# A change to a kernel

A Trainium2 kernel in Tile. Each change is traced through the code before it is run; then its result is given, and at the end why.

## The inputs

From the reference program:

~~~python
D_MODEL = 1024
BATCH = 1
SEQ = 256
DEPTH = 2
CHUNK = 64
Q_BLOCK = 128
D_MIX = D_MODEL
LRU_WIDTH = D_MIX // 2
LRU_BLOCKS = 8
LRU_BLOCK_W = LRU_WIDTH // LRU_BLOCKS
CONV_W = 4
RG_C = 8.0
ATTN_WIDTH = D_MIX - LRU_WIDTH
DIFF_HEADS = 4
DIFF_VDIM = ATTN_WIDTH // DIFF_HEADS
DIFF_DH = DIFF_VDIM // 2
ROPE_THETA = 10000.0
D_IN = 2 * LRU_WIDTH + 3 * ATTN_WIDTH
D_FF = 3 * D_MODEL
N_EXPERTS = 8
TOP_K = 2
N_DENSE = (DEPTH + 1) // 2
N_MOE = DEPTH // 2
EPS = 1e-6
MAX_OFFSET_CHUNKS = 64
kernel_name = 'hybrid_rglru_diffattn_moe_adaln'
~~~

The reference program's inputs, by name, type and shape:

~~~text
x: float32 [1, 256, 1024]
c: float32 [1, 1024]
positions: int32 [1, 256]
ada_w: float32 [2, 1024, 6144]
ada_b: float32 [2, 6144]
ln1_g: float32 [2, 1024]
ln2_g: float32 [2, 1024]
w_in: float32 [2, 1024, 2560]
conv_w: float32 [2, 4, 512]
conv_b: float32 [2, 512]
gate_a_w: float32 [2, 8, 64, 64]
gate_a_b: float32 [2, 512]
gate_x_w: float32 [2, 8, 64, 64]
gate_x_b: float32 [2, 512]
lru_lambda: float32 [2, 512]
lam_q1: float32 [2, 64]
lam_k1: float32 [2, 64]
lam_q2: float32 [2, 64]
lam_k2: float32 [2, 64]
subln_g: float32 [2, 128]
w_out: float32 [2, 1024, 1024]
ffn_w_gate: float32 [1, 1024, 3072]
ffn_w_up: float32 [1, 1024, 3072]
ffn_w_down: float32 [1, 3072, 1024]
moe_router: float32 [1, 1024, 8]
moe_w_gate: float32 [1, 8, 1024, 3072]
moe_w_up: float32 [1, 8, 1024, 3072]
moe_w_down: float32 [1, 8, 3072, 1024]
final_g: float32 [1024]
~~~

## The kernel

This version passes the check below. Parts that the changes do not touch are left out, as marked.

~~~python
import math
from contextlib import ExitStack
import numpy as np
import concourse.bass as bass
import concourse.tile as tile
from concourse import mybir
F32 = mybir.dt.float32
F32R = mybir.dt.float32r
I32 = mybir.dt.int32
U32 = mybir.dt.uint32
AF = mybir.ActivationFunctionType
ALU = mybir.AluOpType
AX = mybir.AxisListType
PSUM = bass.MemoryType.PSUM
P = 128
D = 1024
S = 256
NT = S // P
NK = D // P
L = 2
H = 4
# ... lines 22 to 31 left out
AHEAD = 3
C_ID, C_TRI, C_IOTA, C_SEL, C_INV = 0, 128, 256, 384, 388
C_N = 392
Q_LN1, Q_LN2, Q_CW, Q_CB, Q_BA, Q_BX, Q_LAM, Q_SUB, Q_N = 0, 8, 16, 32, 36, 40, 44, 48, 49
class Kernel:
    def __init__(self, ctx, tc, a):
        self.ctx, self.tc, self.nc, self.a = ctx, tc, tc.nc, a
        ctx.enter_context(tc.manual_schedule())
        self.const = ctx.enter_context(tc.tile_pool(name="const", bufs=1))
        self.rawp = ctx.enter_context(tc.tile_pool(name="rawp", bufs=RAW_BUFS))
        self.whp = ctx.enter_context(tc.tile_pool(name="whp", bufs=SPLIT_BUFS))
        self.wlp = ctx.enter_context(tc.tile_pool(name="wlp", bufs=SPLIT_BUFS))
        self.small = ctx.enter_context(tc.tile_pool(name="small", bufs=2))
# ... lines 45 to 48 left out
        self.ready = []
        self.later = []
        self.dbg = {}
    def want(self, ap):
        self.stream.append([ap, None])
# ... lines 54 to 59 left out
        t = pool.tile([P, 4096], F32, tag="raw", name="raw")
        self.nc.sync.dma_start(t, ap)
        return t
    def split_next(self):
        nc = self.nc
        c, h = divmod(self.spos * PIECE, 4096)
        self.spos += 1
        if h == 0:
            self.stream[c][1] = self.raw_chunk(self.stream[c][0])
        raw = self.stream[c][1][:, h:h + PIECE]
        wh = self.whp.tile([P, PIECE], F32R, tag="wh", name="wh")
        wl = self.wlp.tile([P, PIECE], F32R, tag="wl", name="wl")
        nc.scalar.activation(wh, raw, AF.Copy)
        nc.vector.tensor_tensor(wl, raw, wh.bitcast(F32), op=ALU.subtract)
        for q in range(0, PIECE, 1024):
            self.ready.append((wh[:, q:q + 1024], wl[:, q:q + 1024]))
    def quarter(self, n):
        self.tick()
        self.refill()
        return [w.rearrange("p (a b) -> p a b", a=n) for w in self.ready.pop(0)]
    def refill(self):
        while len(self.ready) < 1 + AHEAD and self.spos * PIECE < 4096 * len(self.stream):
            self.split_next()
    def after(self, n, fn):
        self.later.append([n, fn])
# ... lines 85 to 91 left out
    def flush(self):
        while self.later:
            self.tick()
    def mm3(self, out, xh, xl, wh, wl, start, stop, w_stationary=False):
        mm = self.nc.tensor.matmul
        if w_stationary:
            mm(out, lhsT=wh, rhs=xh, start=start, stop=False)
            mm(out, lhsT=wh, rhs=xl, start=False, stop=False)
            mm(out, lhsT=wl, rhs=xh, start=False, stop=stop)
        else:
            mm(out, lhsT=xh, rhs=wh, start=start, stop=False)
            mm(out, lhsT=xh, rhs=wl, start=False, stop=False)
            mm(out, lhsT=xl, rhs=wh, start=False, stop=stop)
    def setup(self, tmp):
        nc, a, const = self.nc, self.a, self.const
        cst = const.tile([P, C_N], F32, name="cst")
        par = const.tile([P, L, Q_N], F32, name="par")
        ccol = const.tile([P, NK], F32, name="ccol")
        self.x = const.tile([P, NT, D], F32, name="x")
        pos = tmp.tile([P, S + NT], I32, name="pos")
        lam = tmp.tile([P, L, 4, 64], F32, name="lam")
# ... lines 113 to 127 stand in the diff
        self.sel = cst[:, C_SEL:C_SEL + 4]
        inv = cst[:, C_INV:C_INV + 1]
        self.par = par
        self.ones = const.tile([P, P], F32, name="ones")
        nc.gpsimd.memset(self.ones, 1.0)
        self.csil = self.pre.tile([P, NK], F32, name="csil")
        nc.scalar.activation(self.csil, ccol, AF.Silu)
        yield
        posf = tmp.tile([P, S + NT], F32, tag="posf", name="posf")
        nc.vector.tensor_copy(posf, pos)
        ang = tmp.tile([P, S], F32, tag="ang", name="ang")
        nc.vector.tensor_scalar(ang, posf[:, :S], inv, None, op0=ALU.mult)
        magic = 12582912.0
        self.sincos = self.pre.tile([P, 2, S], F32, name="sincos")
        for i in range(2):
            n = tmp.tile([P, S], F32, tag="nturn", name="nturn")
            nc.vector.tensor_scalar(n, ang, 1.0 / (2 * math.pi), 0.25 * i, op0=ALU.mult, op1=ALU.add)
            nc.vector.tensor_scalar(n, n, magic, None, op0=ALU.add)
            nc.vector.tensor_scalar(n, n, magic, None, op0=ALU.subtract)
            r = tmp.tile([P, S], F32, tag="rang", name="rang")
            c1 = 6.28125
            c2 = float(np.float32(round((2 * math.pi - c1) * 2 ** 20) / 2 ** 20))
# ... lines 150 to 157 left out
        chi = tmp.tile([P, S + NT], I32, tag="chi", name="chi")
        nc.vector.tensor_scalar(chi, pos, 6, None, op0=ALU.arith_shift_right)
        chf = tmp.tile([P, S + NT], F32, tag="chf", name="chf")
        nc.vector.tensor_copy(chf, chi)
        self.mask = self.pre.tile([P, NT, S], F32, name="mask")
        for t in range(NT):
            nc.vector.tensor_scalar(self.mask[:, t, :], chf[:, :S], chf[:, S + t:S + t + 1], -3e38,
                                    op0=ALU.is_gt, op1=ALU.mult)
        self.nlam = const.tile([P, L], F32, name="nlam")
        pr = tmp.tile([P, L, 2, 64], F32, tag="pr", name="pr")
        nc.vector.tensor_tensor(pr, lam[:, :, 0:4:2, :], lam[:, :, 1:4:2, :], op=ALU.mult)
        dots = tmp.tile([P, L, 2], F32, tag="dots", name="dots")
# ... lines 170 to 175 left out
        sp = tmp.tile([P, L, 4], F32, tag="sp", name="sp")
        ab = tmp.tile([P, L, 4], F32, tag="ab", name="ab")
        nc.scalar.activation(ab, lamr, AF.Abs)
        u = tmp.tile([P, L, 4], F32, tag="spu", name="spu")
        nc.scalar.activation(u, ab, AF.Exp, scale=-1.0)
        den = tmp.tile([P, L, 4], F32, tag="spd", name="spd")
        nc.vector.tensor_scalar(den, u, 2.0, None, op0=ALU.add)
        nc.vector.reciprocal(den, den)
        z = tmp.tile([P, L, 4], F32, tag="spz", name="spz")
        nc.vector.tensor_tensor(z, u, den, op=ALU.mult)
        z2 = tmp.tile([P, L, 4], F32, tag="spz2", name="spz2")
        nc.vector.tensor_tensor(z2, z, z, op=ALU.mult)
        acc = tmp.tile([P, L, 4], F32, tag="spacc", name="spacc")
        nc.vector.memset(acc, 2.0 / 17)
        for k in range(7, -1, -1):
            nc.vector.tensor_tensor(acc, acc, z2, op=ALU.mult)
            nc.vector.tensor_scalar(acc, acc, 2.0 / (2 * k + 1), None, op0=ALU.add)
        nc.vector.tensor_tensor(acc, acc, z, op=ALU.mult)
        nc.vector.tensor_scalar(sp, lamr, -1.0, 0.0, op0=ALU.mult, op1=ALU.max)
        nc.vector.tensor_tensor(sp, sp, acc, op=ALU.add)
        self.sp4 = const.tile([P, L, 4], F32, name="sp4")
        self.spm8 = const.tile([P, L, 4], F32, name="spm8")
        nc.vector.tensor_scalar(self.sp4, sp, 4.0, None, op0=ALU.mult)
        nc.vector.tensor_scalar(self.spm8, sp, -8.0, None, op0=ALU.mult)
        self.subg = const.tile([P, L], F32, name="subg")
# ... lines 201 to 214 stand in the diff
        for i in range(4):
            raw = self.ahead.pop(0) if self.ahead else self.raw_chunk(self.a["ada"][l, g, i])
            raw = raw.rearrange("p (k c) -> p k c", k=2)
            for kk in range(2):
                k = 2 * i + kk
                for j in range(4):
                    nc.tensor.matmul(ps[32 * j:32 * j + 32, :], lhsT=self.csil[:, k:k + 1].to_broadcast([P, 32]),
                                     rhs=raw[:, kk, j * 512:(j + 1) * 512], start=(k == 0), stop=(k == NK - 1))
                yield
        nc.vector.tensor_tensor(row, ps, row, op=ALU.add)
        yield
    def mod_cols(self, row, w, name):
        nc = self.nc
        cp = self.psum.tile([P, 4, 4], F32, tag="tr", name="colps")
        for q in range(4):
            nc.tensor.matmul(cp[:, q, :], lhsT=row[:, q * P:(q + 1) * P], rhs=self.sel, start=True, stop=True)
        cols = self.small.tile([P, 2, 4], F32, tag=name, name=name, bufs=1)
        nc.vector.tensor_copy(cols, cp[:, :, 2 * w:2 * w + 2].rearrange("p q j -> p j q"))
        return cols.rearrange("p j q -> p (j q)")
    def mod_rows(self, out, row, w):
        nc = self.nc
        for jj in range(2):
            gp = self.psum.tile([P, 512], F32, tag="row", name="rowps")
            nc.tensor.matmul(gp, lhsT=self.sel[:, 2 * w + jj:2 * w + jj + 1].to_broadcast([P, P]), rhs=row, start=True, stop=True)
            nc.scalar.activation(out[:, jj * 512:(jj + 1) * 512], gp, AF.Copy)
    def rsqrt(self, ss, n, cnt, name):
# ... lines 241 to 248 left out
        for _ in range(3):
# ... lines 250 to 253 left out
    def rstd(self, wide):
        nc = self.nc
        ss = self.small.tile([P, NT], F32, tag="ss", name="ss")
        for t in range(NT):
            nc.scalar.activation(wide("junk"), self.x[:, t, :], AF.Square, accum_out=ss[:, t:t + 1])
        return self.rsqrt(ss, D, NT, "rn")
    def normed(self, wide):
        nc = self.nc
        r = self.rstd(wide)
        xn = [wide("xn") for _ in range(NT)]
        for t in range(NT):
            nc.vector.tensor_scalar(xn[t], self.x[:, t, :], r[:, t:t + 1], None, op0=ALU.mult)
        return xn
    def wide(self, name):
        return self.pre.tile([P, D], F32, tag="xn", name=name, bufs=2)
    def flipped(self, xn):
        out = []
        for b in range(0, NK, 2):
            ps = self.psum.tile([P, 2, S], F32, tag="h", name="hps")
            for i in range(2):
                for t in range(NT):
                    self.nc.tensor.transpose(ps[:, i, t * P:(t + 1) * P], xn[t][:, (b + i) * P:(b + i + 1) * P],
                                             self.ident)
            out.append(ps)
# ... lines 278 to 284 stand in the diff
            ps = flipped[b // 2]
            hf = self.wide("hf")[:, :2 * S].rearrange("p (a b) -> p a b", a=2)
            for i in range(2):
# ... lines 288 to 293 stand in the diff
        if act:
            nc.scalar.activation(hi, src, AF.Copy)
        else:
            nc.vector.tensor_copy(hi, src)
        nc.vector.tensor_tensor(lo, src, hi.bitcast(F32), op=ALU.subtract)
    def gain(self, lng, sc, name):
        g = self.small.tile([P, NK], F32, tag=name, name=name, bufs=1)
        self.nc.vector.scalar_tensor_tensor(g, sc, 1.0, lng, op0=ALU.add, op1=ALU.mult)
        return g
    def proj_T(self, hh, hl, done):
        for half in range(2):
            ps = self.psum.tile([P, 2, S], F32, tag="z", name="zps")
            for m in range(2):
                wh, wl = self.quarter(NK)
                for k in range(NK):
                    self.mm3(ps[:, m, :], hh[:, k, :], hl[:, k, :], wh[:, k, :], wl[:, k, :],
                             k == 0, k == NK - 1, w_stationary=True)
                if m:
                    done(half, ps)
                yield
    def columns(self, ps, xh, xl):
        for g in range(4):
            wh, wl = self.quarter(2)
            for t in range(len(ps)):
                ts = slice(t * P, (t + 1) * P)
                for kk in range(2):
                    k = 2 * g + kk
                    self.mm3(ps[t], xh[:, k, ts], xl[:, k, ts], wh[:, kk, :], wl[:, kk, :], k == 0, k == NK - 1)
    def rows_of(self, ps, xh, xl, first, last):
        for b in range(4):
            wh, wl = self.quarter(2)
            for t in range(len(ps)):
                ts = slice(t * P, (t + 1) * P)
                for n in range(2):
                    self.mm3(ps[t][n], xh[:, b, ts], xl[:, b, ts], wh[:, n, :], wl[:, n, :],
                             first and b == 0, last and b == 3)
    def rope(self, za, zb, name):
# ... lines 331 to 343 stand in the diff
        return out
    def lru_conv(self, l, g, zps):
        nc, par = self.nc, self.par
        if g == 0:
            self.xr = self.work.tile([P, 4, S + 3], F32, tag="sm", name="xr", bufs=2)
            self.xc = self.work.tile([P, 4, S], F32, tag="xc", name="xc")
            nc.gpsimd.memset(self.xr[:, :, 0:3], 0.0)
        xr, xc = self.xr, self.xc
        nc.scalar.activation(xr[:, 2 * g:2 * g + 2, 3:], zps, AF.Copy)
        for i in (2 * g, 2 * g + 1):
            w = par[:, l, Q_CW + 4 * i:Q_CW + 4 * i + 4]
            nc.scalar.activation(xc[:, i, :], zps[:, i % 2, :], AF.Identity, scale=w[:, 3:4],
                                 bias=par[:, l, Q_CB + i:Q_CB + i + 1])
        for i in (2 * g, 2 * g + 1):
            w = par[:, l, Q_CW + 4 * i:Q_CW + 4 * i + 4]
            for j in range(3):
                nc.vector.scalar_tensor_tensor(xc[:, i, :], xr[:, i, j:j + S], w[:, j:j + 1], xc[:, i, :],
                                               op0=ALU.mult, op1=ALU.add)
    def lru_gates(self, l):
        nc = self.nc
        self.gates = []
        for which, qb in ((0, Q_BA), (1, Q_BX)):
            gt = self.work.tile([P, 4, S], F32, tag=f"gate{which}", name=f"gate{which}")
            for g in range(2):
                ps = self.psum.tile([P, 2, S], F32, tag="s", name="gps")
                for m in range(2):
                    i = 2 * g + m
                    nc.tensor.matmul(ps[:, m, :], lhsT=self.gw[:, which * 4 + i, :], rhs=self.xc[:, i, :],
                                     start=True, stop=True)
                for m in range(2):
                    i = 2 * g + m
                    nc.scalar.activation(gt[:, i, :], ps[:, m, :], AF.Sigmoid,
                                         bias=self.par[:, l, qb + i:qb + i + 1])
            self.gates.append(gt)
    def lru_decay(self, l):
        nc = self.nc
        r, ig = self.gates
        th = self.wide("th").rearrange("p (a b) -> p a b", a=4)
        a0 = self.wide("a0").rearrange("p (a b) -> p a b", a=4)
        self.th, self.a0 = th, a0
        for i in range(4):
            nc.scalar.activation(th[:, i, :], r[:, i, :], AF.Tanh, scale=self.sp4[:, l, i:i + 1])
            nc.scalar.activation(a0[:, i, :], r[:, i, :], AF.Exp, scale=self.spm8[:, l, i:i + 1])
        nc.vector.tensor_tensor(ig, ig, self.xc, op=ALU.mult)
        nc.vector.scalar_tensor_tensor(th, a0, 1.0, th, op0=ALU.add, op1=ALU.mult)
        nc.vector.tensor_scalar(a0, th, -1.0, 1.0, op0=ALU.mult, op1=ALU.add)
        nc.vector.scalar_tensor_tensor(th, th, 2.0, th, op0=ALU.subtract, op1=ALU.mult)
    def lru_scan(self):
        nc = self.nc
        r, ig = self.gates
        nc.scalar.activation(self.th, self.th, AF.Sqrt, scale=-1.0)
        nc.vector.tensor_tensor(ig, ig, self.th, op=ALU.mult)
        for i in range(4):
            nc.vector.tensor_tensor_scan(r[:, i, :], self.a0[:, i, :], ig[:, i, :], 0.0, op0=ALU.mult,
                                         op1=ALU.add)
# ... lines 399 to 405 stand in the diff
        nc = self.nc
        hs = self.gates[0][:, 2 * g:2 * g + 2, :]
        nc.vector.tensor_tensor(hs, hs, self.gy[g], op=ALU.mult)
        self.cut(hi[:, 2 * g:2 * g + 2, :], lo[:, 2 * g:2 * g + 2, :], hs)
    def softmax(self, l, qr, kr, hp, t):
        nc = self.nc
        s = self.work.tile([P, 4, S + 3], F32, tag="sm", name="sm", bufs=2)[:, :, 0:S]
        s = s.rearrange("p (c g) k -> p c g k", c=2)
        for c in range(2):
            ps = self.psum.tile([P, 2, S], F32, tag="s", name="sps")
            rows = slice(32 * (2 * hp + c), 32 * (2 * hp + c) + 32)
            for g in range(2):
                for b in range(2):
                    nc.tensor.matmul(ps[:, g, :], lhsT=qr[rows, b, g, t * P:(t + 1) * P], rhs=kr[rows, b, g, :],
                                     start=(b == 0), stop=(b == 1))
            nc.vector.scalar_tensor_tensor(s[:, c], ps, SCALE, self.mask[:, t:t + 1, :].to_broadcast([P, 2, S]),
                                           op0=ALU.mult, op1=ALU.add)
        mx = self.small.tile([P, 2, 2], F32, tag="mx", name="mx")
        nc.vector.tensor_reduce(mx, s, axis=AX.X, op=ALU.max, negate=True)
        sm = self.small.tile([P, 2, 2], F32, tag="sums", name="sums")
        for c in range(2):
            for g in range(2):
                nc.scalar.activation(s[:, c, g, :], s[:, c, g, :], AF.Exp, bias=mx[:, c, g:g + 1],
                                     accum_out=sm[:, c, g:g + 1])
        rc = self.small.tile([P, 2, 2], F32, tag="rc", name="rc")
        nc.vector.reciprocal(rc, sm)
        nc.vector.tensor_scalar(rc[:, 1], rc[:, 1], self.nlam[:, l:l + 1], None, op0=ALU.mult)
        for g in range(2):
            nc.scalar.activation(s[:, 1, g, :], s[:, 1, g, :], AF.Copy, scale=rc[:, 1, g:g + 1])
            nc.vector.scalar_tensor_tensor(s[:, 0, g, :], s[:, 0, g, :], rc[:, 0, g:g + 1], s[:, 1, g, :],
                                           op0=ALU.mult, op1=ALU.add)
        return s[:, 0]
    def attend(self, hp, s, v, ops):
        nc = self.nc
        tp = self.psum.tile([P, 2, NT, P], F32, tag="tr", name="pT")
        for g in range(2):
            for j in range(NT):
                nc.tensor.transpose(tp[:, g, j, :], s[:, g, j * P:(j + 1) * P], self.ident)
        pT = self.work.tile([P, 2, NT, P], F32, tag="pT", name="pTs")
        nc.scalar.activation(pT, tp, AF.Copy)
        for g in range(2):
            h = hp + 2 * g
            for j in range(NT):
                nc.tensor.matmul(ops[:, h, :], lhsT=pT[:, g, j, :], rhs=v[:, j, h * P:(h + 1) * P],
                                 start=(j == 0), stop=(j == NT - 1))
# ... lines 451 to 461 stand in the diff
        nc = self.nc
        ts = slice(t * P, (t + 1) * P)
        tp = self.psum.tile([P, H, P], F32, tag="tr", name="oT")
        for h in range(H):
            nc.tensor.transpose(tp[:, h, :], o[:, h, :], self.ident)
# ... lines 467 to 480 stand in the diff
        nc = self.nc
        hh = self.work.tile([P, 4, nt * P], F32R, tag="fh", name="fh", bufs=2)
        hl = self.work.tile([P, 4, nt * P], F32R, tag="fl", name="fl", bufs=2)
        sg = [self.work.tile([P, 512], F32, tag="sg", name="sg", bufs=2) for t in range(nt)]
        gate = [self.psum.tile([P, 512], F32, tag="gu", name="gps") for _ in range(nt)]
        self.columns(gate, xh, xl)
        def act():
            for t in range(nt):
                nc.scalar.activation(sg[t], gate[t], AF.Silu)
        self.after(1, act)
        up = [self.psum.tile([P, 512], F32, tag="gu", name="ups") for _ in range(nt)]
        self.columns(up, xh, xl)
        def mul():
            for t in range(nt):
                nc.vector.tensor_tensor(sg[t], sg[t], up[t], op=ALU.mult)
        def flip(t):
            tp = self.psum.tile([P, 4, P], F32, tag="tr", name="hT")
            for b in range(4):
                nc.tensor.transpose(tp[:, b, :], sg[t][:, b * P:(b + 1) * P], self.ident)
            self.after(1, lambda: self.cut(hh[:, :, t * P:(t + 1) * P], hl[:, :, t * P:(t + 1) * P], tp, act=True))
        self.after(1, mul)
        for t in range(nt):
            self.after(3 + t, lambda t=t: flip(t))
        return hh, hl
    def down_unit(self, u, ps, hT):
        self.rows_of(ps, hT[0], hT[1], u == 0, u == NU - 1)
    def want_glu(self, g, u, d):
        order = []
        for i in range(NU + 1):
            if i < NU:
                order += [g[i], u[i]]
            if i > 0:
                order.append(d[i - 1])
        for ap in order:
            self.want(ap)
    def layer_mix(self, l, flipped, fill):
        nc = self.nc
        def run(n):
            for _ in range(n):
                next(fill, None)
        hh, hl = self.modulated_T(flipped, self.gain1, self.shift1)
        got = {}
        def put(name, then=None):
            def done(half, ps):
                got[name, half] = ps
                if then is not None:
                    then(half, ps)
            return done
        def roped(name):
            def then(half, ps):
                if half:
                    def fn():
                        got[name] = self.rope(got[name, 0], got[name, 1], name)
                    self.after(1, fn)
            return then
        def soft(t, hp):
# ... lines 537 to 543 stand in the diff
        for _ in self.proj_T(hh, hl, put("q", roped("q"))):
            pass
        self.gw = self.pre.tile([P, 8, P], F32, tag="gw", name="gw")
# ... lines 547 to 595 stand in the diff
        for _ in steps:
            pass
        self.shift1 = self.mod_cols(self.rows[0], 0, "shift1")
        sc = self.mod_cols(self.rows[0], 1, "scale1")
        self.gain1 = self.gain(self.par[:, l, Q_LN1:Q_LN1 + NK], sc, "gain1")
# ... lines 601 to 606 stand in the diff
        sc = self.mod_cols(self.rows[2], 0, "scale2")
        self.gain2 = self.gain(self.par[:, l, Q_LN2:Q_LN2 + NK], sc, "gain2")
        return xn
    def second_gate(self):
        self.g2 = self.const.tile([P, D], F32, tag="g2", name="g2")
        self.mod_rows(self.g2, self.rows[2], 1)
    def dense(self, flipped):
        nc = self.nc
        hh, hl = self.modulated_T(flipped, self.gain2, self.shift2)
        ps = [[self.psum.tile([P, 512], F32, tag="acc", name="dps") for _ in range(2)] for _ in range(NT)]
        hT = None
        self.second_gate()
        nc.sync.dma_start(self.rout, self.a["rout"])
        for u in range(NU):
            new = self.glu_unit(u, NT, hh, hl)
            if hT is not None:
                self.down_unit(u - 1, ps, hT)
            hT = new
        self.flush()
        self.down_unit(NU - 1, ps, hT)
        self.residual(ps, self.g2)
    def route(self, xn):
        nc, small = self.nc, self.small
        lps = [self.psum.tile([P, NE], F32, tag="gu", name="lps") for _ in range(NT)]
        for b, ps in zip(range(0, NK, 2), self.flipped(xn)):
            hf = self.work.tile([P, 2, S], F32, tag="ef", name="hf", bufs=2)
# ... lines 633 to 644 left out
        for t in range(NT):
# ... lines 646 to 656 left out
            sm = small.tile([P, 1], F32, tag="tops", name="tops")
            nc.vector.tensor_tensor(sm, e[:, 0:1], e[:, 1:2], op=ALU.add)
            nc.vector.reciprocal(sm, sm)
            nc.vector.tensor_scalar(e, e, sm, None, op0=ALU.mult)
# ... lines 661 to 667 left out
        rk = self.psum.tile([P, NT + 1, NE], F32, tag="tr", name="rk")
# ... lines 669 to 690 left out
    def gather_pair(self, e0, rank, xh, xl):
        nc, work = self.nc, self.work
# ... lines 693 to 697 left out
        for j in range(2):
            tp = self.psum.tile([P, NT, P], F32, tag="tr", name="plT")
# ... lines 700 to 702 left out
            nc.scalar.activation(pt, tp, AF.Copy)
            pts.append(pt)
            outs.append((work.tile([P, NK, P], F32R, tag="eh", name="eh", bufs=3),
                         work.tile([P, NK, P], F32R, tag="el", name="el", bufs=3)))
        self.pairs.append((outs, pts))
        for b in range(0, NK, 2):
            ps = self.psum.tile([P, 2, 2 * P], F32, tag="sc", name="gaps")
# ... lines 710 to 721 left out
    def scatter(self, e, y, pt, gate):
        nc, work = self.nc, self.work
        parts = []
        for n in range(2):
# ... lines 726 to 731 left out
            parts.append((yh, yl))
            yield
        for n in range(2):
            ns = slice(n * 512, (n + 1) * 512)
            yh, yl = parts[n]
            for t in range(NT):
                ps = self.psum.tile([P, 512], F32, tag="sc", name="scps")
# ... lines 739 to 743 left out
    def spread(self, first, every, steps):
        def fn():
# ... lines 746 to 749 left out
            self.after(every, fn)
        self.after(first, fn)
    def experts(self):
# ... lines 753 to 755 left out
        self.work = self.moe
        xn = self.normed(lambda name: self.moe.tile([P, D], F32, tag="eh", name=name, bufs=3))
        for t in range(NT):
            self.cut(xh[:, t, :], xl[:, t, :], xn[t], act=True)
        rank, gate = self.route(xn)
        self.pairs = []
        for _ in self.gather_pair(0, rank, xh, xl):
            pass
        for e in range(NE):
# ... lines 765 to 768 left out
            y = [self.psum.tile([P, 512], F32, tag="y", name="yps") for _ in range(2)]
# ... lines 770 to 775 left out
            if e == NE - 1:
                self.flush()
            self.down_unit(NU - 1, [y], hT)
            self.spread(1, 1, self.scatter(e, y, pts[e % 2], gate))
        self.flush()
# ... lines 781 to 787 left out
    def stream_plain(self, e, rank, gate, xh, xl):
        nc, work, a = self.nc, self.work, self.a
        pl = work.tile([P, NT, 2 * P], F32R, tag="pl", name="pl2", bufs=2)[:, :, 0:P]
        self.place(rank, e, P, pl, slice(0, P))
        tp = self.psum.tile([P, NT, P], F32, tag="tr", name="plT2")
# ... lines 793 to 795 left out
        nc.scalar.activation(pt, tp, AF.Copy)
        ef = work.tile([P, NK, P], F32, tag="eh", name="ef2", bufs=3)
        for b in range(0, NK, 4):
            ps = self.psum.tile([P, 4, P], F32, tag="sc", name="gaps2")
# ... lines 800 to 807 left out
        y = [self.psum.tile([P, 512], F32, tag="y", name="yps2") for _ in range(2)]
        for u in range(NU):
            pss = []
            for w in ("mg", "mu"):
                raw = self.raw_chunk(a[w][e, u]).rearrange("p (k c) -> p k c", k=NK)
                ps = self.psum.tile([P, 512], F32, tag="gu", name="gups2")
                for k in range(NK):
                    nc.tensor.matmul(ps, lhsT=ef[:, k, :], rhs=raw[:, k, :], start=(k == 0), stop=(k == NK - 1))
                pss.append(ps)
# ... lines 817 to 819 left out
            tp = self.psum.tile([P, 4, P], F32, tag="tr", name="hT2")
# ... lines 821 to 823 left out
            nc.scalar.activation(hT, tp, AF.Copy)
            raw = self.raw_chunk(a["md"][e, u]).rearrange("p (b n) -> p b n", b=4)
            for n in range(2):
                for b in range(4):
                    nc.tensor.matmul(y[n], lhsT=hT[:, b, :], rhs=raw[:, b, n * 512:(n + 1) * 512],
                                     start=(u == 0 and b == 0), stop=(u == NU - 1 and b == 3))
        for _ in self.scatter(e, y, pt, gate):
            pass
    def final(self):
        nc = self.nc
        fg = self.work.tile([P, D], F32, tag="fg", name="fg")
        nc.scalar.dma_start(fg, self.a["final_g"].to_broadcast([P, D]))
        o = self.work.tile([P, NT, D], F32, name="o")
        r = self.rstd(lambda name: self.work.tile([P, D], F32, tag="junk", name=name, bufs=2))
        for t in range(NT):
            nc.vector.scalar_tensor_tensor(o[:, t, :], self.x[:, t, :], r[:, t:t + 1], fg, op0=ALU.mult,
                                           op1=ALU.mult)
            nc.sync.dma_start(self.a["out"][:, t, :], o[:, t, :])
    def build(self):
        a, tc = self.a, self.tc
# ... lines 844 to 850 stand in the diff
            else:
                for e in range(NE):
# ... lines 853 to 869 stand in the diff
                if l == 0:
                    with pool(name="dense", bufs=1) as self.work:
                        self.dense(self.flipped(xn))
                if l == L - 1:
                    self.second_gate()
        with pool(name="moe", bufs=1) as self.moe:
            self.experts()
        with pool(name="fin", bufs=1) as self.work:
            self.final()
class Banks:
    def __init__(self, pool, uses):
        self.pool, self.uses, self.at = pool, uses, {u: 0 for u in uses}
    def tile(self, shape, dtype, tag, name):
        banks = self.uses[tag]
        b = banks[self.at[tag] % len(banks)]
        self.at[tag] += 1
        n = int(np.prod(shape[1:]))
        t = self.pool.tile([P, 512], dtype, tag=f"bank{b}", name=name, bufs=1)[:, :n]
        if len(shape) == 3:
            t = t.rearrange("p (a b) -> p a b", a=shape[1])
        if len(shape) == 4:
            t = t.rearrange("p (a b c) -> p a b c", a=shape[1], b=shape[2])
        return t
def layout(i):
    f = lambda v: np.ascontiguousarray(np.asarray(v))
    r = {}
    W = f(i["ada_w"]).reshape(L, 4, 2, P, 3, 2048)
    r["ada"] = f(W.transpose(0, 4, 1, 3, 2, 5)).reshape(L, 3, 4, P, 4096)
# ... lines 898 to 908 stand in the diff
        out.append(f(w).reshape(L, P, 4096))
    r["win"] = f(np.stack(out, 1))
    rows = lambda w: f(np.moveaxis(w.reshape(w.shape[:-2] + (w.shape[-2] // 512, 4, P, D)), -2, -3)).reshape(
        w.shape[:-2] + (w.shape[-2] // 512, P, 4096))
    colsof = lambda w: f(np.moveaxis(w.reshape(w.shape[:-2] + (NK, P, NU, 512)), (-2, -3, -4), (-4, -3, -2))).reshape(
        w.shape[:-2] + (NU, P, 4096))
    r["wout"] = rows(f(i["w_out"]))
    r["fg"], r["fu"], r["fd"] = colsof(f(i["ffn_w_gate"])[0]), colsof(f(i["ffn_w_up"])[0]), rows(f(i["ffn_w_down"])[0])
    r["mg"], r["mu"], r["md"] = colsof(f(i["moe_w_gate"])[0]), colsof(f(i["moe_w_up"])[0]), rows(f(i["moe_w_down"])[0])
    r["rout"] = f(f(i["moe_router"])[0].reshape(NK, P, NE).transpose(1, 0, 2))
    r["x"] = f(f(i["x"])[0].reshape(NT, P, D).transpose(1, 0, 2))
    r["ccol"] = f(f(i["c"])[0].reshape(NK, P).T)
    pos = f(i["positions"])[0]
    r["pos"] = f(np.concatenate([np.broadcast_to(pos, (P, S)), pos.reshape(NT, P).T], 1))
    lam = np.stack([f(i[n]) for n in ("lam_q1", "lam_k1", "lam_q2", "lam_k2")], 1)
    r["lam"] = f(np.broadcast_to(lam[None], (P,) + lam.shape))
    par = np.zeros((P, L, Q_N), np.float32)
# ... lines 926 to 935 left out
    gw = np.zeros((L, P, 8, P), np.float32)
# ... lines 937 to 942 left out
    cst = np.zeros((P, C_N), np.float32)
    cst[:, C_ID:C_ID + P] = np.eye(P)
    cst[:, C_TRI:C_TRI + P] = np.triu(np.ones((P, P)), 1)
    cst[:, C_IOTA:C_IOTA + P] = np.arange(P)
    for j in range(4):
        cst[32 * j, C_SEL + j] = 1.0
    cst[:, C_INV] = np.tile(10000.0 ** (-np.arange(0, 64, 2) / 64), 4)
    r["cst"] = cst
    r["final_g"] = f(i["final_g"]).reshape(1, D)
    return r
def kernel(**inputs):
# ... lines 954 to 963 left out
    o = np.asarray(r.results[0]["o_out"])
    return np.ascontiguousarray(o.transpose(1, 0, 2)).reshape(1, S, D)
~~~

## The check

Each version is built for the chip and then run in the instruction-level simulator with its race detector on. The run must end, and the outputs must be finite and agree with the reference within bounds. A version can fail by a data race, a semaphore race, a deadlock, NaN or inf, wrong values, a read of memory that it has not written, or a refusal by the build. The simulator fills memory that was never written with NaN and refuses most reads of bytes that still belong to an earlier tile. Tile gives a tile its slot at its first write; tiles of one tag take their slots in the order in which the code first writes them, while other ready work may be reordered; a deadlock over slots is found when the kernel is built. The race detector takes semaphore waits and drains, with what follows from them, as order. Queue order serves between TensorE's matmuls and transposes, except in the row-tile case below; on another engine it does not order a compute instruction's write after an earlier compute instruction's read, whatever the distance. It also counts as data races, when nothing orders them, two engines on one PSUM bank and 32-partition quadrant, reads included; two matmuls from different row tiles of one tiling mode into one bank and quadrant; and two Pool instructions in which different Q7 cores both read or both write the same 16 partitions, the cores being counted from each operand's start partition. A wait on an engine's compute instruction covers its earlier compute instructions. Most reads of SBUF or PSUM bytes last written under another tensor's name are refused, padding included.

## Change 1, to the kernel above

~~~diff
--- before.py
+++ after.py
@@ -113,15 +113,15 @@
         self.rout = const.tile([P, NK, NE], F32, name="rout")
         dma = nc.sync.dma_start
         dma(ccol, a["ccol"])
+        dma(self.x, a["x"])
+        dma(cst, a["cst"])
         self.ahead = [self.raw_chunk(a["ada"][0, 0, 0])]
-        dma(cst, a["cst"])
         dma(pos, a["pos"])
         dma(par, a["par"])
         self.ahead.append(self.raw_chunk(a["ada"][0, 0, 1]))
-        dma(self.x, a["x"])
         dma(lam, a["lam"])
         self.ahead.append(self.raw_chunk(a["ada"][0, 0, 2]))
-        self.load_layer(0)
+        self.rows = [self.mod_row(0, 0), None, None]
         self.ident = cst[:, C_ID:C_ID + P]
         self.tri = cst[:, C_TRI:C_TRI + P]
         self.iota = cst[:, C_IOTA:C_IOTA + P]
@@ -201,14 +201,12 @@
         for l in range(L):
             nc.vector.tensor_scalar(self.subg[:, l:l + 1], par[:, l, Q_SUB:Q_SUB + 1], 1.0 - LINIT[l], None,
                                     op0=ALU.mult)
-    def load_layer(self, l):
-        nc = self.nc
-        self.rows = []
-        for g in range(3):
-            row = self.pre.tile([P, 512], F32, tag=f"row{g}", name=f"row{g}")
-            nc.gpsimd.memset(row, 0.0)
-            nc.sync.dma_start(row[0:P:32], self.a["adab"][l, :, g])
-            self.rows.append(row)
+    def mod_row(self, l, g):
+        nc = self.nc
+        row = self.pre.tile([P, 512], F32, tag=f"row{g % 2}", name=f"row{g}")
+        nc.gpsimd.memset(row, 0.0)
+        nc.sync.dma_start(row[0:P:32], self.a["adab"][l, :, g])
+        return row
     def ada(self, l, g, row):
         nc = self.nc
         ps = self.psum.tile([P, 512], F32, tag="ada", name="adaps")
@@ -278,7 +276,6 @@
         return out
     def modulated_T(self, flipped, gain, shift):
         nc = self.nc
-        self.refill()
         hh = self.pre.tile([P, NK, S], F32R, tag="hh", name="hh")
         hl = self.pre.tile([P, NK, S], F32R, tag="hl", name="hl")
         for b in range(0, NK, 2):
@@ -288,6 +285,8 @@
                 nc.scalar.activation(hf[:, i, :], ps[:, i, :], AF.Identity,
                                      scale=gain[:, b + i:b + i + 1], bias=shift[:, b + i:b + i + 1])
             self.cut(hh[:, b:b + 2, :], hl[:, b:b + 2, :], hf)
+            if len(self.ready) < 1 + AHEAD:
+                self.split_next()
         return hh, hl
     def cut(self, hi, lo, src, act=False):
         nc = self.nc
@@ -331,13 +330,13 @@
         nc = self.nc
         out = self.work.tile([P, 2, 2, S], F32, tag=name, name=name)
         sin, cos = [self.sincos[:, i:i + 1, :].to_broadcast([P, 2, S]) for i in range(2)]
-        t1 = self.work.tile([P, 2, S], F32, tag="rt", name="rt1", bufs=3)
-        t2 = self.work.tile([P, 2, S], F32, tag="rt", name="rt2", bufs=3)
+        t1 = self.work.tile([P, 2, S], F32, tag="rt", name="rt1", bufs=2)
+        t2 = self.work.tile([P, 2, S], F32, tag="rt", name="rt2", bufs=2)
         nc.vector.tensor_tensor(t1, za, cos, op=ALU.mult)
         nc.vector.tensor_tensor(t2, zb, sin, op=ALU.mult)
         nc.vector.tensor_tensor(out[:, 0], t1, t2, op=ALU.subtract)
-        t1 = self.work.tile([P, 2, S], F32, tag="rt", name="rt3", bufs=3)
-        t2 = self.work.tile([P, 2, S], F32, tag="rt", name="rt4", bufs=3)
+        t1 = self.work.tile([P, 2, S], F32, tag="rt", name="rt3", bufs=2)
+        t2 = self.work.tile([P, 2, S], F32, tag="rt", name="rt4", bufs=2)
         nc.vector.tensor_tensor(t1, zb, cos, op=ALU.mult)
         nc.vector.tensor_tensor(t2, za, sin, op=ALU.mult)
         nc.vector.tensor_tensor(out[:, 1], t1, t2, op=ALU.add)
@@ -399,7 +398,7 @@
     def lru_gelu(self, yps):
         self.gy = []
         for ps in yps:
-            gy = self.work.tile([P, 2, S], F32, tag="rt", name="gy", bufs=3)
+            gy = self.work.tile([P, 2, S], F32, tag="rt", name="gy", bufs=2)
             self.nc.scalar.activation(gy, ps, AF.Gelu_apprx_tanh)
             self.gy.append(gy)
     def lru_out(self, g, hi, lo):
@@ -451,11 +450,11 @@
     def head_norm(self, ops):
         nc = self.nc
         ss = self.small.tile([P, H], F32, tag="oss", name="oss")
-        o = self.work.tile([P, H, P], F32, tag="rt", name="o", bufs=3)
+        o = self.work.tile([P, H, P], F32, tag="o", name="o", bufs=2)
         for h in range(H):
             nc.scalar.activation(o[:, h, :], ops[:, h, :], AF.Square, accum_out=ss[:, h:h + 1])
         r = self.rsqrt(ss, P, H, "ro")
-        o = self.work.tile([P, H, P], F32, tag="rt", name="o", bufs=3)
+        o = self.work.tile([P, H, P], F32, tag="o", name="o", bufs=2)
         nc.vector.tensor_tensor(o, ops, r[:, :, None].to_broadcast([P, H, P]), op=ALU.mult)
         return o
     def heads_T(self, l, t, o, hi, lo):
@@ -467,14 +466,14 @@
         nc.scalar.activation(hi[:, 4:8, ts], tp, AF.Copy, scale=self.subg[:, l:l + 1])
         nc.vector.scalar_tensor_tensor(lo[:, 4:8, ts], tp, self.subg[:, l:l + 1], hi[:, 4:8, ts].bitcast(F32),
                                        op0=ALU.mult, op1=ALU.subtract)
-    def out_proj(self, c, ps, hi, lo):
-        self.rows_of(ps, hi[:, 4 * c:4 * c + 4], lo[:, 4 * c:4 * c + 4], c == 0, c == 1)
+    def out_proj(self, c, ps, hi, lo, first, last):
+        self.rows_of(ps, hi[:, 4 * c:4 * c + 4], lo[:, 4 * c:4 * c + 4], first, last)
     def residual(self, ps, grow):
         nc = self.nc
         for t in range(NT):
             for n in range(2):
                 ns = slice(n * 512, (n + 1) * 512)
-                tmp = self.work.tile([P, 512], F32, tag="rt", name="res", bufs=3)
+                tmp = self.work.tile([P, 512], F32, tag="rt", name="res", bufs=2)
                 nc.vector.tensor_tensor(tmp, ps[t][n], grow[:, ns], op=ALU.mult)
                 nc.vector.tensor_tensor(self.x[:, t, ns], self.x[:, t, ns], tmp, op=ALU.add)
     def glu_unit(self, u, nt, xh, xl):
@@ -537,7 +536,7 @@
             got["s", t, hp] = self.softmax(l, got["q"], got["k"], hp, t)
         def att(t, hp):
             if hp == 0:
-                got["o", t] = self.psum.tile([P, H, P], F32, tag="o", name="ops")
+                got["o", t] = self.psum.tile([P, H, P], F32, tag=f"o{t}", name="ops")
             self.attend(hp, got["s", t, hp], v, got["o", t])
         def norm(t):
             got["on", t] = self.head_norm(got["o", t])
@@ -547,49 +546,53 @@
         nc.sync.dma_start(self.gw, self.a["gw"][l])
         for _ in self.proj_T(hh, hl, put("k", roped("k"))):
             pass
-        for _ in self.proj_T(hh, hl, put("x", lambda g, ps: self.after(1, lambda: self.lru_conv(l, g, ps)))):
+        vps = [self.psum.tile([P, 512], F32, tag=g, name="vps") for g in ("z", "o1")]
+        v = self.work.tile([P, NT, 512], F32, tag="v", name="v")
+        def copy_v():
+            for t in range(NT):
+                nc.scalar.activation(v[:, t, :], vps[t], AF.Copy)
+        after = self.after
+        after(3, lambda: soft(0, 0))
+        after(5, copy_v)
+        after(5, lambda: soft(0, 1))
+        after(6, lambda: att(0, 0))
+        after(7, lambda: soft(1, 0))
+        after(8, lambda: att(0, 1))
+        after(9, lambda: soft(1, 1))
+        after(9, lambda: norm(0))
+        after(10, lambda: self.lru_gates(l))
+        after(11, lambda: att(1, 0))
+        after(11, lambda: self.lru_decay(l))
+        after(12, lambda: att(1, 1))
+        self.columns(vps, hh, hl)
+        for _ in self.proj_T(hh, hl, put("x", lambda g, ps: after(1, lambda: self.lru_conv(l, g, ps)))):
             pass
-        self.after(2, lambda: self.lru_gates(l))
-        self.after(3, lambda: soft(0, 0))
-        self.after(5, lambda: soft(0, 1))
-        self.after(6, lambda: self.lru_decay(l))
-        self.after(7, lambda: self.lru_gelu([got["y", 0], got["y", 1]]))
-        self.after(8, self.lru_scan)
         for _ in self.proj_T(hh, hl, put("y")):
             pass
-        vps = [self.psum.tile([P, 512], F32, tag=g, name="vps") for g in ("z", "o")]
-        v = self.work.tile([P, NT, 512], F32, tag="v", name="v")
-        self.columns(vps, hh, hl)
+        self.flush()
         mh = self.pre.tile([P, NK, S], F32R, tag="hh", name="mh")
         ml = self.pre.tile([P, NK, S], F32R, tag="hl", name="ml")
-        for t in range(NT):
-            nc.scalar.activation(v[:, t, :], vps[t], AF.Copy)
-        self.flush()
-        att(0, 0)
-        soft(1, 0)
-        att(0, 1)
+        norm(1)
+        self.lru_scan()
+        self.lru_gelu([got["y", 0], got["y", 1]])
+        run(4)
+        self.heads_T(l, 0, got["on", 0], mh, ml)
+        run(2)
+        self.heads_T(l, 1, got["on", 1], mh, ml)
+        ps = [[self.psum.tile([P, 512], F32, tag="wo", name="wops") for _ in range(2)] for _ in range(NT)]
         for g in range(2):
-            self.lru_out(g, mh, ml)
-        soft(1, 1)
-        norm(0)
-        run(2)
-        ps = [[self.psum.tile([P, 512], F32, tag="wo", name="wops") for _ in range(2)] for _ in range(NT)]
-        self.after(2, lambda: self.heads_T(l, 0, got["on", 0], mh, ml))
-        self.after(3, lambda: att(1, 0))
-        self.out_proj(0, ps, mh, ml)
-        att(1, 1)
-        norm(1)
+            after(1 + g, lambda g=g: self.lru_out(g, mh, ml))
+        self.out_proj(1, ps, mh, ml, True, False)
         run(100)
         g1 = self.wide("g1")
         self.mod_rows(g1, self.rows[1], 0)
-        self.heads_T(l, 1, got["on", 1], mh, ml)
-        self.out_proj(1, ps, mh, ml)
+        self.out_proj(0, ps, mh, ml, False, True)
         self.residual(ps, g1)
     def first_mod(self, l, k0, setup=()):
         steps = self.ada(l, 0, self.rows[0])
+        xn = self.normed(self.wide)
         for _ in setup:
             pass
-        xn = self.normed(self.wide)
         for _ in range(k0):
             next(steps)
         flipped = self.flipped(xn)
@@ -601,6 +604,7 @@
         return flipped
     def last_mod(self, l):
         xn = self.normed(self.wide) if l == 0 else None
+        self.rows[2] = self.mod_row(l, 2)
         for _ in self.ada(l, 2, self.rows[2]):
             pass
         self.shift2 = self.mod_cols(self.rows[1], 1, "shift2")
@@ -844,7 +848,7 @@
         for l in range(L):
             for c in range(5):
                 self.want(a["win"][l, c])
-            for c in range(2):
+            for c in (1, 0):
                 self.want(a["wout"][l, c])
             if l == 0:
                 self.want_glu(a["fg"], a["fu"], a["fd"])
@@ -853,17 +857,18 @@
                     self.want_glu(a["mg"][e], a["mu"][e], a["md"][e])
         pool = tc.tile_pool
         ps = self.ctx.enter_context(pool(name="psum", bufs=1, space=PSUM))
-        self.psum = Banks(ps, dict(ada=[0], s=[1, 2], z=[3, 4, 5], o=[6], tr=[7], wo=[1, 3, 4, 5], row=[2],
+        self.psum = Banks(ps, dict(ada=[0], s=[1, 2], z=[3, 4, 5], o0=[0], o1=[6], tr=[7], wo=[1, 2, 3, 6], row=[4, 5],
                                    h=[3, 4, 5, 6], gu=[0, 1, 2], acc=[3, 4, 5, 6], y=[3, 4], sc=[5, 6]))
         with pool(name="pre", bufs=1) as self.pre:
             with pool(name="setup", bufs=1) as tmp:
                 setup = self.setup(tmp)
                 next(setup)
-                flipped = self.first_mod(0, 5, setup)
+                flipped = self.first_mod(0, 2, setup)
             for l in range(L):
                 if l:
-                    self.load_layer(l)
+                    self.rows[0] = self.mod_row(l, 0)
                     flipped = self.first_mod(l, 8)
+                self.rows[1] = self.mod_row(l, 1)
                 with pool(name="mix", bufs=1) as self.work:
                     self.layer_mix(l, flipped, self.ada(l, 1, self.rows[1]))
                     xn = self.last_mod(l)
@@ -898,11 +903,11 @@
     r["adab"] = f(f(i["ada_b"]).reshape(L, 3, 4, 512).transpose(0, 2, 1, 3))
     W = f(i["w_in"])
     qk = np.arange(512).reshape(2, 4, 2, 32).transpose(2, 0, 1, 3).ravel()
-    cols = [1024 + qk, 1536 + qk, np.arange(512), 512 + np.arange(512), 2048 + np.arange(512)]
+    cols = [1024 + qk, 1536 + qk, 2048 + np.arange(512), np.arange(512), 512 + np.arange(512)]
     out = []
     for n, c in enumerate(cols):
         w = W[:, :, c].reshape(L, NK, P, 512)
-        if n == 4:
+        if n == 2:
             w = w.transpose(0, 2, 1, 3)
         else:
             w = w.reshape(L, NK, P, 4, P).transpose(0, 2, 3, 1, 4)
~~~

### Trace

1. Diff, in order.
- Setup: loads of `x` and `cst` move earlier; `load_layer(0)` becomes `mod_row(0, 0)`.
- `mod_row`: tags `row0`/`row1` by `g % 2`.
- `modulated_T`: the leading `refill` goes; a conditional `split_next` runs per pair of blocks.
- `rope`, `lru_gelu`, `residual`: tag `rt` goes from 3 to 2 slots.
- `head_norm`: its own tag `o`, 2 slots.
- `out_proj`: explicit `first`/`last`.
- `layer_mix`: V is projected second to last no more but third; attention and LRU work are put on ticks 3 to 12; `out_proj(1)` runs before `out_proj(0)`.
- `first_mod`: `normed` before the rest of setup. `last_mod`: creates row 2.
- Stream order of `wout` is (1, 0); banks `o0=[0]`, `o1=[6]`, `wo=[1,2,3,6]`, `row=[4,5]`; `cols` reordered with the V layout at `n == 2`.

2. Do the rows survive sharing? Row 0 is last read by `mod_cols(self.rows[0], 1, "scale1")`. Row 2 is made in `last_mod`, later, and is read there and in `second_gate`; for layer 0 that is in `dense`, before `mod_row(1, 0)`. Row 1 is read by `mod_rows(g1, ...)` and by `mod_cols(self.rows[1], 1, "shift2")`, both before `mod_row(1, 1)`. One slot for each tag is enough.

3. Does early `normed` read anything unloaded? It reads `self.x`, whose DMA precedes it in `setup`'s first part. `ident` is set there too, ahead of `flipped`. `rsqrt`'s body is partly left out and takes only `ss`. The `wide` tiles junk, junk, xn, xn pass through two slots in order.

4. Do weights match their uses? Chunks are q, k, v, x, y; code consumes q, k, `columns(vps)`, x, y. V is columns 2048 onward and keeps the transpose at `n == 2`. `wout` chunk 1 is consumed with `mh[:, 4:8]`, start true at b = 0, and chunk 0 with stop true at b = 3. Values agree.

5. Number the ticks from the registrations just before `self.columns(vps, hh, hl)`. Each `quarter` ticks once: columns takes 1 to 4, x takes 5 to 8, y takes 9 to 12. K's rope runs at 1. The z banks run q 3,4; k 5,3; vps 4; x 5,3; y 4,5. x0 is first written after tick 5 and k0 in bank 5 was read at 1. x1 starts at 7, k1 in bank 3 was read at 1. y0 in bank 4 starts at 9, V was copied at 5. y1 in bank 5 starts at 11, x0 was read by the convolution at 7. These banks close.

6. Other banks. `o0` uses bank 0 from 6 to `norm(0)` at 9; ada next uses it at `run(4)`. `o1` uses bank 6 from 11, vps[1] having been copied at 5. `wo` takes 1, 2 (gates read at 10), 3 (x1 read at 9) and 6 (`norm(1)` earlier in the code). `row` takes 4 and 5 after gelu. In `dense` the `acc` tiles are named before `second_gate` but first written after it, so slots at first write keep that order sound.

7. Tag `rt` with two slots: rope's first pair is consumed before its second pair; the two `gy` tiles live until `lru_out`, and `residual` comes later. Tag `o`: norm(0) leaves one tile live, norm(1)'s scratch takes the other slot and frees it before the result. Both close.

8. Tag `sm` has two slots and serves both `xr` (`tag="sm", name="xr", bufs=2`) and each softmax tile. Who is live at which tick?
- Tick 3: `soft(0, 0)` writes A.
- Tick 5: `soft(0, 1)` writes B.
- Tick 6: `att(0, 0)` is A's last reader, A frees.
- Tick 7: `soft(1, 0)` writes C in A's slot. x half 0 ended at quarter 6, so `after(1, ... lru_conv(l, g, ps))` also falls on 7 and `memset(self.xr...)` wants a slot.
- Tick 8: `att(0, 1)` is B's last reader.
- Tick 9: `soft(1, 1)` writes E; `lru_conv` for g = 1 also runs, the last reader of `xr`.
- Tick 11: `att(1, 0)` is C's last reader.
At tick 7, B, C and `xr` overlap in program order, three tiles on two slots.

9. Can tick 7 still resolve across engines? `xr`'s memset (Pool) and its copy (ScalarE) wait for B's release, made by TensorE transposes at tick 8. TensorE needs before them only the tick-7 quarter, whose weights were split ahead (`AHEAD = 3`), and bank 7, which att(0, 0)'s earlier ScalarE copy frees. If engines run apart, this one can resolve; if the builder walks one program order, it is stuck here.

10. Tick 9. The body of `tick` is left out; with callbacks in list order, `soft(1, 1)`, registered before the projection, precedes the g = 1 convolution, appended after quarter 8. E's first write is `nc.vector.scalar_tensor_tensor(s[:, c], ps, ...)`. Slots are held by C, until tick 11, and `xr`. `xr` is released only after g = 1's `nc.vector.scalar_tensor_tensor(xc[:, i, :], xr[:, i, j:j + S], ...)`. Both stand on VectorE, the write of E first. `tc.manual_schedule()` suggests that the written order is kept on each engine; the Trainium skill's PSUM page calls the VectorE queue strict FIFO. E's write waits for a reader behind it in its own queue, and the other slot's reader, `att(1, 0)` at 11, comes two ticks later and in C's turn. That is a cycle.

11. Could C's release rescue E? `att(1, 0)` is TensorE work at tick 11. Before it in TensorE order stand gates at tick 10, which read `xc` completed by g = 1's VectorE work, itself behind E's write. So no.

12. Compare the old order: `xr` was done by the first y tick, before `soft(0, 0)`, and each later softmax followed the attend that freed a slot. Three were never live, so the passing state did not depend on this.

13. Remaining: `modulated_T`'s `split_next` lacks the stream bound, but its three calls precede the expert weights, so the stream is not exhausted. SBUF: `rt` −2 KiB, `o` +4 KiB, one row fewer −2 KiB, net about zero. `lru_out` at ticks 1 and 2 of `out_proj(1)` writes blocks 0 to 3 before `out_proj(0)` reads them.

14. The forecast is a deadlock over `sm` slots found at build, at tick 7 or 9 of layer 0. The doubt is the unseen callback order and whether the scheduler may move the convolution ahead of the blocked softmax write; no other fault competes.

Verdict before the run: it deadlocks (chance of passing: 17 in 100).

### Result

The version deadlocked.

~~~text
DeadlockException: Deadlock detected!
Tile raw_1230 (needed by I-1231, InstDMACopy from kernel.py::61) is waiting for a slot of tag 'raw' (without tag= or offset=, a tile's tag is its name) of pool 'rawp' (bufs=5); all of that tag's slots are held by raw_1160, raw_1170, raw_1187, raw_751, raw_999.
Tile row0_2877 (needed by I-2878, InstMemset from kernel.py::207) is waiting for a slot of tag 'row0' (without tag= or offset=, a tile's tag is its name) of pool 'pre' (bufs=1); all of that tag's slots are held by row2_1401.
Tile sm_889 (needed by I-895, InstTensorScalarPtr from kernel.py::420) is waiting for a slot of tag 'sm' (without tag= or offset=, a tile's tag is its name) of pool 'mix' (bufs=2); all of that tag's slots are held by sm_782, xr_809.
Tile gps_978 (needed by I-979, InstMatmult from kernel.py::370) is waiting for a slot of tag 'bank1' of pool 'psum' (bufs=1); all of that tag's slots are held by sps_890.
If the tiles on a line above must be live at the same time, raise bufs= for their tag or give some of them another tag.
  line 966, in kernel: with tile.TileContext(nc) as tc, ExitStack() as ctx:
~~~

## Trying a fix

Step 10 found it: `sm_889`, first written by I-895 at line 420, is tick 9's `soft(1, 1)`; `sm_782` is `soft(1, 0)`'s tile and `xr_809` the convolution's. `gps_978` waits behind it for `sps_890`'s bank. The last softmax must follow the second convolution, without a third slot.

~~~diff
--- before.py
+++ after.py
@@ -559,5 +559,5 @@
         after(7, lambda: soft(1, 0))
         after(8, lambda: att(0, 1))
-        after(9, lambda: soft(1, 1))
+        after(10, lambda: soft(1, 1))
         after(9, lambda: norm(0))
         after(10, lambda: self.lru_gates(l))
~~~

At tick 10 the last softmax follows the tick-9 convolution, so `xr` is released ahead of it on VectorE; `soft(1, 0)` keeps the other slot until 11. The gates then reuse banks 1 and 2 after the softmax reads, and `att(1, 1)` at 12 still follows. No SBUF is added. The unseen `tick` body matters less now. A race or a space fault hidden behind the deadlock remains the main risk. Chance of passing: 80 in 100.

The patched version passed the check.

The patched version passed, so the cycle over `sm` was the only fault that the check found; it was not run on a chip. The patch cures it and gives up one tick of earliness for the last softmax. "must follow the second convolution" is too strong, even without a third slot: by the same rule, `att(1, 0)` placed after `soft(1, 0)` and before `soft(1, 1)` would free the slot of `sm_782` first. That order was not run. Naming the tiles by tick rests on the left-out `tick` body. Other tags needed no mending.

## Why change 1 failed

The deciding rule comes from the check and the message, together with the written order that `tc.manual_schedule()` keeps on each engine: a tile's first write waits until a slot of its tag is free, so under that order a release that stands behind that write in its own queue cannot be the one that lets it go. Before the change, the second convolution ran on the first y tick, ahead of `soft(0, 0)`, and each later softmax found a slot that an earlier attend or `xr` had given up.

On a chip. The build stops while the instructions are being ordered, so no program exists and nothing reaches a chip.

The trace in hindsight. Steps 8 and 10 decided it: `sm` has two slots, and E's write stands before the last reader of `xr`. Step 11 closed the other slot through `xc`; it missed the wait for bank 1 that the message prints.

Step 1 is false: "V is projected second to last no more"; V was projected last, fifth of five. Step 9 is false: "TensorE needs before them only the tick-7 quarter"; the score matmuls of `soft(1, 0)` stand there too, in banks 1 and 2, and they can proceed. Step 12 is false: "each later softmax followed the attend that freed a slot"; in the old order `soft(0, 1)` preceded every attend and took the slot that `xr` had given up.

The result settles step 14's "tick 7 or 9" as 9, since `xr` already holds a slot. The patched version bears this out: it leaves tick 7 as it was and passes. Step 10 rested on the unseen `tick` body, step 3 on the partly hidden `rsqrt`.

To carry over. When callbacks are moved so that a scratch tile's life meets other tiles of its tag, list the holders of each slot at every tick. Then check that at least one release does not depend on the waiting first write, whether through its own engine's queue, through data that later work reads, or through PSUM bank waits.
